# A change to a kernel

A Trainium2 kernel in raw Bass. Each change is traced through the code before it is run; then its result is given, and at the end why.

## The inputs

From the reference program:

~~~python
D_MODEL = 2048
BATCH = 1
SEQ = 256
DEPTH = 1
GRID_W = 64
CTX_LEN = 256
GLA_HEADS = 4
GLA_DK = 128
GLA_DV = 256
GLA_KEY_WIDTH = GLA_HEADS * GLA_DK
GLA_VAL_WIDTH = GLA_HEADS * GLA_DV
GATE_RANK = 16
GATE_TAU = 16.0
CHUNK = 64
FOURIER_GROUPS = 4
FOURIER_GROUP_DIM = 256
FOURIER_WIDTH = FOURIER_GROUPS * FOURIER_GROUP_DIM
N_BRANCHES = 2
D_FF = 4 * D_MODEL
N_MOD = 6
EPS = 1e-6
POS_TEMP = 10000.0
IN_SPLIT_WIDTHS = (GLA_KEY_WIDTH, GLA_KEY_WIDTH, GLA_VAL_WIDTH, GLA_VAL_WIDTH,
                   GATE_RANK, GATE_RANK, FOURIER_WIDTH, N_BRANCHES * D_MODEL)
IN_WIDTH = (2 * GLA_KEY_WIDTH + 2 * GLA_VAL_WIDTH + 2 * GATE_RANK
            + FOURIER_WIDTH + N_BRANCHES * D_MODEL)
HEAD_DIM = 128
D_MIX = D_MODEL
W_A = 6 * HEAD_DIM
W_B = 6 * HEAD_DIM
N_POOL_GROUPS = 4
POOL_WINDOWS = (2, 4, 8, 16)
G_C = HEAD_DIM
W_C = N_POOL_GROUPS * G_C
D_IN_TOT = 3 * W_A + 2 * W_B + W_C
K_SHORT = 3
K_CONFORMER = 31
K_FFN = 3
D_FF_2 = 5632
RMS_EPS = 1e-6
def setup_inputs(seed=0):
    out = dict(first_inputs(seed))
    for name, value in second_inputs(seed + 1).items():
        if name != "x":
            out[name + "_2"] = value
    return out
def setup_inputs(seed=0):
    import zlib
    import numpy as np
    out = dict(_drawn_inputs(seed))
    spreads = {}
    factors = {'ctx': 3.048,
     'c_ctx': 4.659,
     'norm1_g': 2.803,
     'b_lr_f': 7.175,
     'b_lr_b': 8.0,
     'gla_norm_g': 7.379,
     'conv_b_bias_2': 5.937,
     'ln_b_bias_2': 8.0,
     'conv_ffn_bias_2': 6.973,
     'norm2_g': 4.602}
    for name, (base, spread) in spreads.items():
        noise = np.random.default_rng([zlib.crc32(name.encode()), seed]).standard_normal(out[name].shape)
        drawn = base * np.exp(spread * noise) if base else spread * noise
        out[name] = __import__('jax').numpy.asarray(drawn.astype(out[name].dtype))
    for name, factor in factors.items():
        out[name] = (out[name] * factor).astype(out[name].dtype)
    return out
~~~

## The kernel

This version passes the check below. Parts that the changes do not touch are left out, as marked.

~~~python
import concourse.bass as bass
from concourse import mybir
from contextlib import ExitStack
P = 128
D = 2048
NT = 256
KT = D // P
GC = 512
NSLOT = 4
MODS = 6
HEADS, DK, DV = 4, 128, 256
KEYW, VALW, RANK = HEADS * DK, HEADS * DV, 16
# ... lines 13 to 42 left out
LRW = 64
# ... lines 44 to 64 left out
def build(nc, ins, out):
# ... lines 66 to 69 left out
    with ctx:
        def sb(name, shape, dt=f32):
            return ctx.enter_context(nc.sbuf_tensor(name, shape, dt))
        def sem(name):
            return ctx.enter_context(nc.semaphore(name))
        def overlay(hold, nbytes, *tensors):
            made = []
            for group in tensors:
                with ExitStack() as own:
                    made += [own.enter_context(nc.sbuf_tensor(n, s, d)) for n, s, d in group]
            sb(hold, [P, nbytes // 4])
            return made
# ... lines 82 to 95 stand in the diff
        con = sb("con", [P, NCON])
        ones = sb("ones", [P, P])
        rstd = sb("rstd", [P, 2, NT])
        root = sb("root", [P, NT])
        eps = sb("eps", [P, 2])
        posr = sb("posr", [P, 8, 4])
        mpre = sb("mpre", [P, 2, 2, KT])
        mods = sb("mods", [P, 4 * KT])
        a2 = sb("a2", [P, KT])
# ... lines 105 to 111 stand in the diff
            [("lab", [P, 2, KEYW], f32), ("keb", [P, 2, KEYW], f32), ("tq", [P, 2, KEYW], f32),
             ("state", [P, 2, HEADS, DV], f32), ("dft", [P, 2, 2 * NT], f32),
             ("smid", [P, HEADS, DV], f32)],
            [("mh", [P, KT, NT], f32r), ("ml", [P, KT, NT], f32r)],
            [("hf", [P, KT, NT], f32)])
        (xT, kiT, qdT, sT, wlr, lrT, dec, con2, yfh, yfl, xT2) = overlay(
            "region_x", 16384,
            [("xT", [P, KT, NT], f32)],
            [("kiT", [P, HEADS * P], f32), ("qdT", [P, HEADS * P], f32), ("sT", [P, 2, HEADS * P], f32),
             ("wlr", [LRW, KEYW], f32), ("lrT", [LRW, 2 * NT], f32),
# ... lines 122 to 128 stand in the diff
            [("qn", [P, 2, KEYW], f32), ("kn", [P, 2, KEYW], f32), ("vn", [P, 2, VALW], f32),
             ("un", [P, 2, 1024], f32), ("ckn", [P, 2, KEYW], f32), ("cvn", [P, 2, VALW], f32)],
            [("oh", [P, 8, NT], f32r), ("ol", [P, 8, NT], f32r), ("sg", [P, 8, NT], f32),
             ("osb", [P, 2, VALW], f32), ("pbuf", [P, 2, 2 * NT], f32)],
# ... lines 133 to 139 stand in the diff
        sqb = macc[:, :, :].rearrange("p g n -> p (g n)")
        g1b = pbuf[:, :, :].rearrange("p t n -> p (t n)")
        ident = con[:, 0:P]
        fix_w = con[:, P:P + 64].rearrange("p (g t) -> p g t", g=4)
        pair_w = con[:, P + 64:P + 66]
# ... lines 145 to 148 left out
        tiles = lambda ap: ap.rearrange("p (t n) -> p t n", n=NT)
        pcol = lambda name, i=0, n=1: par[:, COL[name] + i:COL[name] + i + n]
        raw_full = [sem(f"raw_full{s}") for s in range(NWIDE)]
        acc_free = [sem(f"acc_free{i}") for i in range(2)]
        names = """hi_n lo_n used mod_used cz_ok c_in par_in con_in x_in ctx_in csig_ok csl_ok cv_ok xt_sb xn_ok ma_ok mo_ok mod_acc macc_n sgm_ok gate_out gate_in0 gate_in1 sg_in
            sq_ok ms_ok rt_ok rs_ok tm_ok t2_ok hi_ok lo_ok mod_a mod_b eps_ok gla_in dft_in mrow_ok
            mT_ps nat_v a_self v_self
            lr_one z_ps ln_ok la_ok cum_ps kexp_ok qexp_ok ke_ok qk_ok qkT_ps qkT_sb sc_ps sc_sb u_ps
            st_ok sm_ok dec_ok o_ok oss_ok ort_ok ons_ok oT_ps ot_ok ohi_ok olo_ok p_ps p_sb y_ps yhi_ok ylo_ok
            x2_sq x2_add x2_ps x2_rt gg_ok u_hi u_lo x4_sq x4_add x4_ps x4_rt x4_s r1_ok x1_ok
# ... lines 159 to 165 stand in the diff
            for i in range(slot, slot + n):
                if PREV[st.k] is not None:
                    c = STREAM[PREV[st.k]]
                    before = STREAM[:PREV[st.k] + 1]
# ... lines 170 to 172 left out
                    elif c == "m":
                        sp.wait_ge(S["mod_acc"], n_mod - EARLY)
                    elif c == "f":
# ... lines 176 to 178 left out
                sp.dma_start(raw_slot(st.k)[:, 0:cols], ins[name][i]).then_inc(raw_full[RING[st.k]], 16)
# ... lines 180 to 188 left out
        def hi_piece(act, st):
            k, j = PIECE[st.p]
            r = st.p % 4
            if j == 0:
                slot_in(act, k)
            if st.p >= 4:
                act.wait_ge(S["used"], st.p - 3)
            nc.scalar.activation(whi[:, r, :], raw_slot(k)[:, 2 * GC * j:2 * GC * (j + 1)], ACT.Copy)\
                .then_inc(S["hi_n"], 1)
            st.p += 1
        def lo_piece(dve, st):
            k, j = PIECE[st.p]
            while EARLY <= st.m < EARLY + LATE and MSLOT[st.m] < k:
                mod_acc(dve, st)
            r = st.p % 4
            dve.wait_ge(S["hi_n"], st.p + 1)
            nc.vector.tensor_tensor(wlo[:, r, :], raw_slot(k)[:, 2 * GC * j:2 * GC * (j + 1)],
                                    whi[:, r, :].bitcast(f32), ALU.subtract).then_inc(S["lo_n"], 1)
            st.p += 1
        def conv_hi(act, st, n=8, met=None):
# ... lines 209 to 211 left out
        def conv_lo(dve, st, n=8, met=None, behind=None):
# ... lines 213 to 217 left out
        def group_done(eng, st):
            eng.wait_ge(S["used"], st.e)
        def feature_piece(pe, st, i, hi, lo, k0, nkt=KT, w=GC):
            r = st.p % 4
            pe.wait_ge(S["lo_n"], st.p + 1)
            for k in range(2 * GC // w):
                kt = k0 + k
                for t in range(w // P):
                    dst = acc[i][:, t * NT:(t + 1) * NT]
                    cols = slice(k * w + t * P, k * w + (t + 1) * P)
                    begin = kt == 0 and t % 2 == 0
                    nc.tensor.matmul(dst, whi[:, r, cols], hi[:, kt, :], start=begin, stop=False,
                                     skip_group_check=True)
                    nc.tensor.matmul(dst, whi[:, r, cols], lo[:, kt, :], start=False, stop=False,
                                     skip_group_check=True)
                    last = nc.tensor.matmul(dst, wlo[:, r, cols], hi[:, kt, :], start=False,
# ... lines 234 to 241 stand in the diff
            pe.wait_ge(S["lo_n"], st.p + 1)
            for k in range(2):
                kt, cols = k0 + k, slice(k * GC, (k + 1) * GC)
                for bank, off, hi, lo, t0 in outs:
                    dst = bank[:, off:off + GC]
# ... lines 247 to 253 stand in the diff
            if st.f[i]:
                pe.wait_ge(acc_free[i], st.f[i])
            st.f[i] += evictions
        def mm_feature(pe, st, i, hi, lo, frees, nkt=KT, w=GC, ready=None, free=None, each=None):
            if free:
                pe.wait_ge(*free)
                st.f[i] += frees
            else:
                acc_wait(pe, st, i, frees)
            for k0 in range(0, nkt, 2 * GC // w):
                if ready and k0 % 4 == 0:
                    ready(k0 // 4)
                if each:
                    each(k0)
                feature_piece(pe, st, i, hi, lo, k0, nkt, w)
        def plain_group(pe, st, i, h, frees, each, between):
            acc_wait(pe, st, i, frees)
# ... lines 271 to 282 left out
        def mm_lr(pe, st, i):
            acc_wait(pe, st, i, 1)
            r = st.p % 4
            pe.wait_ge(S["lo_n"], st.p + 1)
            for kt in range(KT):
                cols = slice(kt * LRW, (kt + 1) * LRW)
# ... lines 289 to 314 left out
        def mod_row(dve, n):
# ... lines 316 to 318 left out
            nc.vector.tensor_copy(mrow[:, :], mp[1][:, n % 2 * GC:(n % 2 + 1) * GC]).then_inc(S["mrow_ok"], 1)
        def mod_out(dve, n):
# ... lines 321 to 323 left out
            bias = par[:, COL["b_mod"] + 4 * g:COL["b_mod"] + 4 * g + 4].rearrange("p (a t) -> p a t", a=1)
            out = mpre[:, :, :, :].rearrange("p v a k -> p v (a k)")[:, :, 4 * g:4 * g + 4]
            nc.vector.tensor_tensor(out, col, bias.to_broadcast([P, 2, 4]), ALU.add).then_inc(S["mo_ok"], 1)
        def mod_acc(dve, st):
# ... lines 328 to 335 left out
            for t in range(4):
                kt, part = 4 * s + t, raw_slot(k)[:, t * GC:(t + 1) * GC]
                if kt == 0:
                    ins = nc.vector.tensor_scalar(macc[:, g % 2, :], part, csl[:, 0:1], None, ALU.mult)
                else:
                    ins = nc.vector.scalar_tensor_tensor(macc[:, g % 2, :], part, csl[:, kt:kt + 1],
                                                         macc[:, g % 2, :], ALU.mult, ALU.add)
                if t < 3:
                    ins.then_inc(S["macc_n"], 1)
                    dve.wait_ge(S["macc_n"], 3 * n + t + 1)
                else:
                    ins.then_inc(S["mod_acc"], 1)
# ... lines 348 to 357 left out
        def late_out(dve, st, bank, p):
            for i, g in enumerate(range(st.t, late_groups(p))):
                dve.wait_ge(S["mT_ps"], 8 + late_groups(p))
                col = bank[:, 16 + 8 * i:24 + 8 * i].rearrange("p (t v) -> p t v", v=2)[:, :, 0:1]
                bias = pcol("b_mod", 4 * (8 + g), 4).rearrange("p (t v) -> p t v", v=1)
                out = mods[:, 4 * g:4 * g + 4].rearrange("p (t v) -> p t v", v=1)
                nc.vector.tensor_tensor(out, col, bias, ALU.add).then_inc(S["mo_ok"], 1)
# ... lines 365 to 375 left out
        F_FFN = [f + 11 + 6 for f in F_OUT2]
        def all_read(eng, counts):
            for i in range(2):
                eng.wait_ge(acc_free[i], counts[i])
# ... lines 380 to 390 left out
        def norm_squares(act, k, src, ready=None):
            for q in range(4):
                n = 4 * k + q
                if n >= 2:
                    act.wait_ge(S["ms_ok"], n - 1)
                if ready:
                    act.wait_ge(S[ready], q + 1)
                nc.scalar.activation(tiles(tmp[:, q % 2, :]), src[:, 4 * q:4 * q + 4, :], ACT.Square)\
                    .then_inc(S["sq_ok"], 1)
        def norm_quad(pe, k, bank, q):
# ... lines 401 to 404 left out
            last.then_inc(S["ms_ok"], 1)
        def norm_sums(pe, k, bank):
            for q in range(4):
                norm_quad(pe, k, bank, q)
        def norm_root(act, k, bank, n=D, e=0):
            act.wait_ge(S["ms_ok"], 4 * k + 4)
            if k:
                act.wait_ge(S["rs_ok"], k)
            nc.scalar.activation(root[:, :], bank[:, 0:NT], ACT.Sqrt, bias=eps[:, e:e + 1],
                                 scale=1.0 / n).then_inc(S["rt_ok"], 1)
        def norm_rstd(dve, k):
            dve.wait_ge(S["rt_ok"], k + 1)
            nc.vector.reciprocal(rstd[:, k % 2, :], root[:, :]).then_inc(S["rs_ok"], 1)
        def rbc(k, n=4):
            return rstd[:, k % 2:k % 2 + 1, :].to_broadcast([P, n, NT])
# ... lines 420 to 438 left out
        def apply_act(act, n0, jobs):
            for i, (hi, src, scale, shift, a, cnt) in enumerate(jobs):
# ... lines 441 to 445 left out
                for t in range(cnt):
                    kt = a + t
                    part = tmp[:, n % 2, t * NT:(t + 1) * NT]
                    last = nc.scalar.activation(part, part if src is None else src[:, kt, :], ACT.Identity,
                                                bias=shift(kt) if shift else 0.0, scale=scale(kt))
# ... lines 451 to 459 left out
        def _(sp):
            st = Turn()
            sp.dma_start(par[:, 0:2 * KT], ins["par"][:, 0:2 * KT]).then_inc(S["c_in"], 16)
            sp.dma_start(posr[:, :, :].rearrange("p k t -> p (k t)"), ins["posr"]).then_inc(S["x_in"], 16)
            sp.dma_start(posc[:, :, :].rearrange("p k t -> p (k t)"), ins["posc"]).then_inc(S["x_in"], 16)
            sp.dma_start(xT[:, :, :].rearrange("p t n -> p (t n)"), ins["xT"]).then_inc(S["x_in"], 16)
            load_mod(sp, st, 4)
            sp.dma_start(ctxT[:, :, :].rearrange("p t n -> p (t n)"), ins["ctxT"]).then_inc(S["ctx_in"], 16)
# ... lines 468 to 502 left out
            for c in range(3):
                pairs = min(4, FT // 4 - 4 * c)
                for p in range(pairs):
                    if c + p == 0:
                        load(sp, st, "w_up_2", FT, 2)
                    load(sp, st, "w_up_2", 4 * (4 * c + p))
                    if c + p == 0:
                        load(sp, st, "w_up_2", FT + 2, 2)
                    else:
# ... lines 512 to 520 stand in the diff
            pool.wait_ge(S["lo_ok"], 7)
            pool.dma_start(wlr[:, :], ins["wlr"]).then_inc(S["gla_in"], 16)
            pool.dma_start(con2[:, :], ins["con2"]).then_inc(S["gla_in"], 16)
            pool.wait_ge(S["nat_v"], 4)
            pool.dma_start(dft[:, :, :], ins["dft"].rearrange("(t p) n -> p t n", p=P))\
                .then_inc(S["dft_in"], 16)
            for f in range(2, FILL):
                pool.wait_ge(acc_free[(f + 1) % 2], F_FILL[(f + 1) % 2] - (FILL - 1 - f) // 2)
                pool.dma_start(gates[f - 2], stage[:, :]).then_inc(S["gate_out"], 16)
            pool.wait_ge(S["gate_out"], 16 * (FILL - 2))
            pool.dma_start(stage[:, :], gates[2]).then_inc(S["gate_in0"], 16)
            pool.wait_ge(S["p_ps"], 4)
            for g in range(2):
                pool.dma_start(sg[:, 4 * g:4 * g + 4, :].rearrange("p t n -> p (t n)"), gates[g])\
# ... lines 535 to 537 left out
            for j in range(2):
                pool.wait_ge(acc_free[j % 2], F_FILL[j % 2] + (3 * j + 1) // 2 + 1)
                pool.dma_start((stage[:, :], g1b)[j], gates[4 + j]).then_inc(S[f"gate_in{j}"], 16)
            pool.wait_ge(acc_free[0], F_FILL[0] + 4)
            pool.dma_start(posc2[:, :, :].rearrange("p k t -> p (k t)"), ins["posc"]).then_inc(S["x_back"], 16)
# ... lines 543 to 548 stand in the diff
            act.dma_start(con[:, :], ins["con"]).then_inc(S["con_in"], 16)
            st = Turn()
            def own(n):
                act.wait_ge(S["a_self"], n)
            act.wait_ge(S["c_in"], 16)
            nc.scalar.activation(csig[:, :, :], pcol("c", 0, 2 * KT).rearrange("p (v k) -> p v k", v=2),
                                 ACT.Sigmoid).then_inc(S["csig_ok"], 1)
            act.wait_ge(S["eps_ok"], 3)
            norm_squares(act, 0, xT, "xt_sb")
            norm_root(act, 0, acc[0])
            act.wait_ge(S["ctx_in"], 16)
            norm_squares(act, 1, ctxT)
# ... lines 561 to 579 left out
            def evict_ctx(i, dst):
                act.wait_ge(S["used"], st.e)
                src = mp[1 - i][:, :].rearrange("p (t n) -> p t n", t=2)
                nc.scalar.activation(dst, src, ACT.Copy).then_inc(acc_free[i], 1)
# ... lines 584 to 594 left out
            nc.scalar.activation(dst[32:32 + RANK], src[32:32 + RANK], ACT.Copy).then_inc(acc_free[0], 1)
            ticks = [0]
            def tick(count):
                for _ in range(count):
# ... lines 599 to 601 left out
                    if j == 7 and f >= 2:
# ... lines 603 to 608 left out
                        else:
                            out.then_inc(acc_free[(f + 1) % 2], 1)
# ... lines 611 to 613 left out
            for m, (src, d, t) in enumerate(SCANS):
# ... lines 615 to 620 left out
                nc.scalar.activation(tq[:, 0, :], tq[:, 0, :], ACT.Exp, scale=-1.0).then_inc(S["a_self"], 1)
                own(a_n + 2)
                a_n += 2
                nc.scalar.activation(tq[:, 0, :], tq[:, 0, :], ACT.Ln, bias=1.0).then_inc(S["ln_ok"], 1)
# ... lines 625 to 631 left out
                if src:
# ... lines 633 to 638 left out
                    for h in range(HEADS):
                        last = nc.scalar.activation(smid[:, h, :], state[:, d, h, :], ACT.Copy,
                                                    scale=dec[:, h, 1:2])
                    last.then_inc(S["sm_ok"], 1)
                tick(T_CUM[m])
                if src:
                    act.wait_ge(S["qkT_ps"], l + 1)
                    nc.scalar.activation(kiT[:, :], mp[0][:, GC:2 * GC], ACT.Copy).then_inc(S["qkT_sb"], 1)
# ... lines 647 to 679 left out
            for j in range(4):
# ... lines 681 to 684 left out
                nc.scalar.activation(tmp[:, 1, :], acc[i][:, :], ACT.Sigmoid).then_inc(acc_free[i], 1)
# ... lines 686 to 689 left out
            for g in range(0, 4):
                C(st)
                i = 1 - g % 2
                act.wait_ge(acc_free[i], F_FILL[i] + 6 + g // 2 + 1)
# ... lines 694 to 704 left out
            def mix_quad(g):
                act.wait_ge(acc_free[g % 2], F_MLP[g % 2] - 1 + g // 2)
# ... lines 707 to 718 left out
            for c in range(0, MLP_CHUNKS):
                for g in range(4):
# ... lines 721 to 723 left out
                    nc.scalar.activation(tmp[:, 0, :], acc[g % 2][:, :], ACT.Relu).then_inc(S["relu_ok"], 1)
# ... lines 725 to 733 left out
            nc.scalar.activation(root[:, :], mp[0][:, 0:NT], ACT.Sqrt, bias=eps[:, 0:1], scale=1.0 / D)\
                .then_inc(S["x4_rt"], 1)
            act.wait_ge(S["x4_s"], 1)
            nc.scalar.activation(root[:, :], sx[:, :], ACT.Sqrt, bias=eps[:, 0:1], scale=1.0 / D)\
                .then_inc(S["x4_rt"], 1)
# ... lines 739 to 742 left out
            nc.scalar.activation(uT[:, 24:30, :], uT[:, 24:30, :], ACT.Sigmoid).then_inc(S["bsig_ok"], 1)
# ... lines 744 to 749 left out
            nc.scalar.activation(mh[:, 0:TA, :], uT[:, 12:12 + TA, :], ACT.Copy).then_inc(S["mxh_ok"], 1)
            act.wait_ge(S["pool_ps"], 1)
            for t in range(TC):
                last = nc.scalar.activation(uT[:, 30 + t, :], mp[0][:, t * NT:(t + 1) * NT], ACT.Copy,
                                            scale=pcol("pool_scale_2", t))
            last.then_inc(S["pool_sb"], 1)
            act.wait_ge(S["pool_sb"], 1)
            nc.scalar.activation(mh[:, TA + TB:KT, :], uT[:, 30:34, :], ACT.Copy).then_inc(S["mxh_ok"], 1)
# ... lines 758 to 764 left out
            for t in range(TB):
                last = nc.scalar.activation(uT[:, 24 + t, :], uT[:, 24 + t, :], ACT.Identity,
                                            bias=pcol("ln_b_bias_2", t), scale=pcol("ln_b_gain_2", t))
# ... lines 768 to 772 left out
            nc.scalar.activation(mh[:, TA:TA + TB, :], uT[:, 24:30, :], ACT.Copy).then_inc(S["mxh_ok"], 1)
            for n in range(4):
                C(st)
                i = 1 - n % 2
                if n < 3:
                    act.wait_ge(acc_free[i], F_U[i] + n // 2 + 1)
# ... lines 779 to 782 left out
                else:
                    group_done(act, st)
                    act.wait_ge(S["yq_ps"], 2)
                    for half in range(2):
                        cols = slice(half * GC, (half + 1) * GC)
                        nc.scalar.activation(tmp[:, 1, cols], acc[i][:, cols], ACT.Square).then_inc(S["y_sq"], 1)
# ... lines 789 to 791 left out
                    act.wait_ge(acc_free[i], F_U[i] + n // 2 + 1)
                if n:
                    act.wait_ge(S["yy_ok"], n)
                for t in range(4):
                    last = nc.scalar.activation(um2[:, t, :], yT[:, 4 * n + t, :], ACT.Square,
                                                scale=pcol("norm_mix_post_2", 4 * n + t))
                last.then_inc(S["gy_sq"], 1)
            for i, (a, n) in enumerate(N2_JOBS):
                act.wait_ge(S["xm_ok"], i + 1)
                for kt in range(a, a + n):
                    last = nc.scalar.activation(hf[:, kt, :], xT2[:, kt, :], ACT.Copy,
                                                scale=pcol("norm_ffn_pre_2", kt))
                last.then_inc(S["hf_ok"], 1)
                act.wait_ge(S["hf_ok"], i + 1)
                nc.scalar.activation(hh[:, a:a + n, :], hf[:, a:a + n, :], ACT.Copy).then_inc(S["fh_ok"], 1)
            act.wait_ge(S["zz_ok"], 1)
            nc.scalar.activation(root[:, :], tmp[:, 0, 0:NT], ACT.Sqrt, bias=eps[:, 0:1], scale=1.0 / D)\
# ... lines 809 to 816 stand in the diff
                        col = 16 * c + 4 * p + t + FT * v
                        last = nc.scalar.activation(
                            up[:, t, :], um[:, t, :], ACT.Identity,
# ... lines 820 to 825 stand in the diff
                            .then_inc(S["gs_ok"], 1)
                    else:
# ... lines 828 to 833 stand in the diff
                for g in range(4):
# ... lines 835 to 847 stand in the diff
            seen = [0]
            def own(ins):
                ins.then_inc(S["v_self"], 1)
                seen[0] += 1
                dve.wait_ge(S["v_self"], seen[0])
            dve.sem_inc(S["tap_ok"], 1)
            nc.vector.memset(ones[:, :], 1.0).then_inc(S["eps_ok"], 1)
            nc.vector.memset(eps[:, 0:1], EPS).then_inc(S["eps_ok"], 1)
            nc.vector.memset(eps[:, 1:2], LN_EPS).then_inc(S["eps_ok"], 1)
            dve.wait_ge(S["csig_ok"], 1)
            dve.wait_ge(S["cz_ok"], 1)
            nc.vector.tensor_tensor(cv[:, :, 0:2], pcol("c", 0, 2 * KT).rearrange("p (v k) -> p k v", v=2),
                                    csig[:, :, :].rearrange("p v k -> p k v"), ALU.mult).then_inc(S["cv_ok"], 1)
            nc.vector.tensor_tensor(csl[:, :], pcol("c", 0, KT), csig[:, 0, :], ALU.mult).then_inc(S["csl_ok"], 1)
# ... lines 862 to 872 left out
            def scaled(v, part):
                dve.wait_ge(S["rs_ok"], v + 1)
                for q in range(4):
                    x = part[:, 4 * q:4 * q + 4, :]
                    nc.vector.tensor_tensor(x, x, rbc(v), ALU.mult).then_inc(S["xn_ok"], 1)
# ... lines 878 to 915 left out
            def evict(i, dst):
                group_done(dve, st)
                src = acc[i][:, :].rearrange("p (t n) -> p t n", t=2)
                nc.vector.tensor_copy(dst, src).then_inc(acc_free[i], 1)
            group_done(dve, st)
            nc.vector.tensor_scalar(qn[:, :, :], acc[0][:, :].rearrange("p (t n) -> p t n", t=2),
                                    float(DK) ** -0.5, None, ALU.mult).then_inc(acc_free[0], 1)
# ... lines 923 to 934 left out
            def tick(count):
                for _ in range(count):
# ... lines 937 to 942 left out
                    elif j == 7 and f < 4:
                        dve.wait_ge(S["sgm_ok"], f - 1)
                        nc.vector.tensor_tensor(stage[:, :], acc[i][:, :], stage[:, :], ALU.mult)\
                            .then_inc(acc_free[i], 1)
            tick(T_FIRST)
            for m, (src, d, t) in enumerate(SCANS):
# ... lines 949 to 974 left out
                if src and d == 0:
                    nc.vector.tensor_copy(osb[:, t, :], mp[0][:, :]).then_inc(S["o_ok"], 1)
# ... lines 977 to 1133 left out
            for g in range(0, 2):
                for b in range(2):
                    if g + b:
                        C(4)
                        for kt in range(16 * (2 * g + b - 1) // 3, 16 * (2 * g + b) // 3):
                            nc.vector.scalar_tensor_tensor(xT2[:, kt, :], xT2[:, kt, :], pcol("final_norm_g", kt),
                                                           rstd[:, 0, :], ALU.mult, ALU.mult).then_inc(S["x1_ok"], 1)
# ... lines 1141 to 1144 left out
            def tap(i, sh):
# ... lines 1146 to 1148 left out
                if sh == KCONV:
                    dve.wait_ge(S["tap_ok"], done + KCONV + 1)
                    ins = nc.vector.tensor_tensor(tile(24), cacc[:, 0, :], cacc[:, 1, :], ALU.add)
                else:
# ... lines 1153 to 1155 left out
                    if sh == 0:
                        ins = nc.vector.tensor_scalar(part, x, w, par[:, ds(COL["conv_b_bias_2"] + i, 1)],
                                                      ALU.mult, ALU.add)
                    elif sh == 1:
                        nc.vector.memset(cacc[:, 1, 0:1], 0.0)
                        ins = nc.vector.tensor_scalar(part, x[:, 0:NT - 1], w, None, ALU.mult)
                    else:
                        ins = nc.vector.scalar_tensor_tensor(part, x[:, 0:NT - sh], w, part, ALU.mult, ALU.add)
                ins.then_inc(S["tap_ok"], 1)
            def taps(g, n0):
                piece = [0]
                def add():
# ... lines 1168 to 1252 left out
            for n in range(4):
# ... lines 1254 to 1258 left out
                nc.vector.tensor_copy(yT[:, 4 * n:4 * n + 4, :], tiles(acc[i][:, :])).then_inc(acc_free[i], 1)
                dve.wait_ge(acc_free[i], F_U[i] + n // 2 + 1)
# ... lines 1261 to 1271 left out
            for i, (a, n) in enumerate(N2_JOBS):
# ... lines 1273 to 1277 left out
                last.then_inc(S["xm_ok"], 1)
# ... lines 1279 to 1281 left out
            fold(yy, um2, False, "yy_ok")
            for i, (a, n) in enumerate(N2_JOBS):
                dve.wait_ge(S["fh_ok"], i + 1)
                nc.vector.tensor_tensor(hl[:, a:a + n, :], hf[:, a:a + n, :], hh[:, a:a + n, :].bitcast(f32),
                                        ALU.subtract).then_inc(S["fl_ok"], 1)
            dve.wait_ge(S["zz_ps"], 1)
            r, z = rstd[:, 0, :], tmp[:, 0, 0:NT]
            own(nc.vector.tensor_tensor(z, mp[1][:, GC:GC + NT], r, ALU.mult))
            own(nc.vector.scalar_tensor_tensor(z, mp[1][:, 0:NT], 2.0, z, ALU.mult, ALU.add))
            own(nc.vector.tensor_tensor(z, z, r, ALU.mult))
            nc.vector.tensor_tensor(z, z, sx[:, :], ALU.add).then_inc(S["zz_ok"], 1)
            dve.wait_ge(S["zz_rt"], 1)
# ... lines 1294 to 1307 stand in the diff
                        for t in range(4):
                            col = COL["conv_ffn_w_2"] + 2 * FT * (2 - sh) + 16 * c + 4 * p + t + FT * v
                            y = up[:, t, sh:NT]
                            last = nc.vector.scalar_tensor_tensor(
                                y, um[:, t, 0:NT - sh], par[:, ds(col, 1)], y,
                                ALU.mult, ALU.add)
                        if sh == 1:
# ... lines 1315 to 1320 stand in the diff
                            .then_inc(S["gu_ok"], 1)
                    else:
                        dve.wait_ge(S["gu_ok"], n + 1)
                        dve.wait_ge(S["cd_ok"], 2 * n + 2)
                        nc.vector.tensor_tensor(tiles(tmp[:, 1, :]), up1[:, :, :], up2[:, :, :], ALU.mult)\
                            .then_inc(S["gm_ok"], 1)
                        dve.wait_ge(S["fhi_ok"], n + 1)
# ... lines 1328 to 1339 stand in the diff
                    ffn_pair(st, c, p, 4 * c + p)
# ... lines 1341 to 1368 stand in the diff
            pe.wait_ge(S["cv_ok"], 1)
            pe.wait_ge(S["eps_ok"], 3)
            pe.wait_ge(S["con_in"], 16)
            for n in range(2):
                for s in range(4):
                    mod_slot(pe, st)
                    norm_quad(pe, n, (acc[0], mp[0])[n], s)
# ... lines 1376 to 1378 left out
            for i, evictions in ((0, 1), (1, 2)):
                acc_wait(pe, st, i, evictions)
# ... lines 1381 to 1406 left out
            for i in range(2):
                acc_wait(pe, st, i, 2)
                for k0 in range(0, KT, 2):
                    token_piece(pe, st, i, k0, mp[1 - i])
                    if i == 1 and k0 == 2:
                        pe.wait_ge(acc_free[0], st.f[0])
# ... lines 1413 to 1415 left out
            def tick(count):
                for _ in range(count):
# ... lines 1418 to 1420 left out
                    if j == 0:
                        acc_wait(pe, st, i, 1)
# ... lines 1423 to 1430 left out
            for i in range(2):
                pe.wait_ge(acc_free[i], evicted[i])
            stc = 0
            for m, (src, d, t) in enumerate(SCANS):
# ... lines 1435 to 1460 left out
                if src:
# ... lines 1462 to 1469 left out
                    for h in range(HEADS):
                        cols = slice(h * P, (h + 1) * P)
# ... lines 1472 to 1535 left out
            for j in range(4):
                for n, (hi, lo, nkt) in enumerate(((hh, hl, KT), (yfh, yfl, 8), (oh, ol, 8))):
                    if j == 0 and n == 2:
                        pe.wait_ge(S["olo_ok"], 2)
                    mm_feature(pe, st, (3 * j + n + 1) % 2, hi, lo, 1, nkt=nkt,
                               ready=None if j + n else o_turned)
# ... lines 1542 to 1552 left out
            def n2_ready(k0):
                pe.wait_ge(S["lo_ok"], 9 + (k0 // 2 if k0 < 4 else 1 + k0 // 4))
            for c in range(0, MLP_CHUNKS):
# ... lines 1556 to 1560 left out
                for g in range(4):
                    mm_feature(pe, st, g % 2, mh, ml, 1, free=(S["rsq_ok"], 4 * c + g + 3) if g < 2 else None,
                               ready=(lambda s: pe.wait_ge(S["hid_ok"], 4 * c + s + 1)) if g == 0 else None)
# ... lines 1564 to 1566 left out
            def u_ready(q):
                pe.wait_ge(S["u_lo"], q + 1)
                if q == 3:
                    pe.wait_ge(S["x4_add"], 6)
                    ones_sum(pe, mp[0][:, 0:NT], tmp[:, 0, :], True, True)
                    ones_sum(pe, mp[0][:, GC:GC + NT], stage[:, :], True, True).then_inc(S["x4_ps"], 1)
# ... lines 1573 to 1583 left out
            pe.wait_ge(S["x4_rt"], 2)
# ... lines 1585 to 1607 left out
            def hf_each(kt):
                for i, (a, n) in enumerate(N2_JOBS):
                    if kt == a:
                        pe.wait_ge(S["hf_ok"], i + 1)
            def zz_sums(s):
                if s == 3:
                    for k, total, sem in ((0, xy, "xy_ok"), (1, yy, "yy_ok")):
# ... lines 1615 to 1620 left out
            def split(s):
                pe.wait_ge(S["fl_ok"], 2 + s)
            def ffn(st, c, pairs, slots):
                for p in range(pairs):
                    for v in range(2):
# ... lines 1626 to 1648 stand in the diff
    same = (t[:, None] // HALF) == (t[None, :] // HALF)
    s, q = t[:, None], t[None, :]
    tau = np.float32(1 / 16)
    con = np.zeros((P, NCON), np.float32)
    con[:, P + 64:P + 66] = np.arange(P)[:, None] % 32 == np.arange(2)
    con[:, 0:P] = np.eye(P)
    con2 = np.zeros((P, 6 * P + 4), np.float32)
# ... lines 1656 to 1674 left out
    posc = lay(np.concatenate([np.sin(ec), np.cos(ec)], -1).astype(np.float32))
    return {"con": con, "con2": con2, "dft": dft, "posr": posr, "posc": posc}
def slots(w, width=GC):
# ... lines 1678 to 1680 left out
def kernel(**inputs):
# ... lines 1682 to 1685 left out
    arrays = dict(constants())
# ... lines 1687 to 1689 left out
    for name in ("w_mod", "w_fourier_out", "w_gla_out", "w_out", "w_mlp_in", "w_mlp_out", "w_out_2", "w_up_2",
                 "w_down_2"):
        arrays[name] = slots(w[name])
    win = w["w_in"]
    arrays["w_in"] = slots(np.concatenate([win[:, C_K:C_GOUT], win[:, C_Q:C_K], win[:, C_U:C_GFFT],
                                           win[:, C_GOUT:C_LR], win[:, C_GFFT:]], 1))
    lr = np.zeros((D, LRW), np.float32)
    lr[:, 0:RANK], lr[:, 32:32 + RANK] = win[:, C_LR:C_LR + RANK], win[:, C_LR + RANK:C_U]
    arrays["w_lr_in"] = lr.reshape(KT, P, LRW).transpose(1, 0, 2).reshape(1, P, KT * LRW)
    wlr = np.zeros((LRW, KEYW), np.float32)
    for d, part in enumerate("fb"):
        wlr[32 * d:32 * d + RANK] = w["w_lr_" + part]
        wlr[32 * d + RANK] = x["b_lr_" + part][0]
    arrays["wlr"] = wlr
    win2 = w["w_in_2"]
# ... lines 1705 to 1710 stand in the diff
    ins = {k: nc.dram_tensor(f"in_{k}", a.shape, mybir.dt.from_np(a.dtype), kind="ExternalInput").ap()
           for k, a in arrays.items()}
    out = nc.dram_tensor("out", (NT, D), mybir.dt.float32, kind="ExternalOutput").ap()
    build(nc, ins, out)
    r = run(nc, [{f"in_{k}": a for k, a in arrays.items()}], core_ids=[0])
    return r.results[0]["out"].reshape(1, NT, D)
~~~

## The check

Each version is built for the chip and then run in the instruction-level simulator with its race detector on. The run must end, and the outputs must be finite and agree with the reference within bounds. A version can fail by a data race, a semaphore race, a deadlock, NaN or inf, wrong values, a read of memory that it has not written, or a refusal by the build. The simulator fills memory that was never written with NaN and refuses most reads of bytes that still belong to an earlier tile.

## Change 1, to the kernel above

~~~diff
--- before.py
+++ after.py
@@ -82,14 +82,13 @@
         raw = sb("raw", [P, NSLOT, 4 * GC])
         whi = sb("whi", [P, 4, 2 * GC], f32r)
         wlo = sb("wlo", [P, 4, 2 * GC], f32r)
-        hh = sb("hh", [P, KT, NT], f32r)
-        hl = sb("hl", [P, KT, NT], f32r)
         tmp = sb("tmp", [P, 2, 4 * NT])
-        (mrow, cv, posc, macc, stage, _, posc2) = overlay(
+        (mrow, cv, posc, macc, stage, _, posc2, post) = overlay(
             "region_s", 8192,
             [("mrow", [P, GC], f32), ("cv", [P, KT, 32], f32), ("posc", [P, 8, 64], f32)],
             [("macc", [P, 2, GC], f32), ("stage", [P, 4 * NT], f32)],
-            [("hold_macc", [P, 2, GC], f32), ("posc2", [P, 8, 64], f32)])
+            [("hold_macc", [P, 2, GC], f32), ("posc2", [P, 8, 64], f32)],
+            [("post", [P, D], f32)])
         csl = sb("csl", [P, KT])
         pw = sb("pw", [P, TC, P])
         par = sb("par", [P, NPARAM])
@@ -105,7 +104,10 @@
         gg = sb("gg", [P, KT])
         fixed = sb("fixed", [P, 4, 16])
         oss = sb("oss", [P, 2, 2 * HEADS])
-        sx = sb("sx", [P, NT])
+        (hh, hl, xN, gN) = overlay(
+            "region_h", 32768,
+            [("hh", [P, KT, NT], f32r), ("hl", [P, KT, NT], f32r)],
+            [("xN", [P, 2, D], f32), ("gN", [P, 2, D], f32)])
         (ch, cl, lab, keb, tq, state, dft, smid, mh, ml, hf) = overlay(
             "region_a", 32768,
             [("ch", [P, KT, NT], f32r), ("cl", [P, KT, NT], f32r)],
@@ -122,7 +124,7 @@
              ("dec", [P, HEADS, 2], f32), ("con2", [P, 6 * P + 4], f32)],
             [("yfh", [P, 8, NT], f32r), ("yfl", [P, 8, NT], f32r)],
             [("xT2", [P, KT, NT], f32)])
-        (ctxT, csig, raw2, qn, kn, vn, un, ckn, cvn, oh, ol, sg, osb, pbuf, uT, cacc, yT, up1, up2, um1, um2, xy, yy, outn) = overlay(
+        (ctxT, csig, raw2, qn, kn, vn, un, ckn, cvn, oh, ol, sg, osb, pbuf, uT, cacc, yT, up1, up2, um1, um2, xy, yy, yN) = overlay(
             "region_b", 36864,
             [("ctxT", [P, KT, NT], f32),
              ("csig", [P, 2, KT], f32), ("raw2", [P, NWIDE - NSLOT, 4 * GC], f32)],
@@ -133,7 +135,9 @@
             [("uT", [P, UT, NT], f32), ("cacc", [P, 2, NT], f32)],
             [("yT", [P, KT, NT], f32), ("up1", [P, 4, NT], f32), ("up2", [P, 4, NT], f32),
              ("um1", [P, 4, NT], f32), ("um2", [P, 4, NT], f32), ("xy", [P, 2 * NT], f32), ("yy", [P, 2 * NT], f32)],
-            [("outn", [P, 2, D], f32)])
+            [("yN", [P, 2, D], f32)])
+        sx = sb("sx", [P, NT])
+        fss = sb("fss", [P, 3, 2, 4])
         gates = nc.dram_tensor("gates", [6, P, 4 * NT], f32, kind="Internal").ap()
         acc = [ctx.enter_context(nc.psum_tensor(f"acc{i}", [P, 4 * NT], f32)) for i in range(2)]
         mp = [ctx.enter_context(nc.psum_tensor(f"mp{i}", [P, 4 * NT], f32)) for i in range(2)]
@@ -159,7 +163,7 @@
             mt_ok mhi_ok mlo_ok x_back relu_ok rsq_ok hhi_ok hid_ok
             bsig_ok tap_ok a_ok mxh_ok mxl_ok pooled_ok pool_ps pool_sb pw_in ln_d ln_sq ln_ps ln_rt
             ln_z ln_sg vt_ok ct_ok cd_ok gs_ok gm_ok fhi_ok fid_ok gate_ok tap2_ok gu_ok f_used y_sq yq_ps y_rt gy_sq xy_ok yy_ok zz_ps zz_ok zz_rt
-            xm_ok hf_ok fh_ok fl_ok out_ps out_sb stored""".split()
+            xm_ok hf_ok fh_ok fl_ok post_in xt_ps xn_sb yf_sq gn_ok ss_ok ss_rt out_ok stored""".split()
         S = {n: sem(n) for n in names}
         block = ctx.enter_context(nc.Block())
         def load(sp, st, name, slot, n=4, cols=4 * GC):
@@ -234,8 +238,8 @@
                                             stop=kt == nkt - 1, skip_group_check=True)
             last.then_inc(S["used"], 1)
             st.p += 1
-        def token_piece(pe, st, i, k0, ctx_bank):
-            outs = [(acc[i], 0, hh, hl, 0), (acc[i], GC, hh, hl, P)]
+        def token_piece(pe, st, i, k0, ctx_bank, both=(hh, hl), nkt=KT):
+            outs = [(acc[i], 0, *both, 0), (acc[i], GC, *both, P)]
             if ctx_bank:
                 outs += [(ctx_bank, 0, ch, cl, 0), (ctx_bank, GC, ch, cl, P)]
             r = st.p % 4
@@ -247,7 +251,7 @@
                     nc.tensor.matmul(dst, hi[:, kt, t0:t0 + P], whi[:, r, cols], start=kt == 0, stop=False)
                     nc.tensor.matmul(dst, hi[:, kt, t0:t0 + P], wlo[:, r, cols], start=False, stop=False)
                     last = nc.tensor.matmul(dst, lo[:, kt, t0:t0 + P], whi[:, r, cols], start=False,
-                                            stop=kt == KT - 1)
+                                            stop=kt == nkt - 1)
             last.then_inc(S["used"], 1)
             st.p += 1
         def acc_wait(pe, st, i, evictions):
@@ -512,9 +516,12 @@
                         load(sp, st, "w_up_2", 4 * (FT // 4 + 4 * c + p))
                 for g in range(4):
                     load(sp, st, "w_down_2", 11 * g + 4 * c, pairs)
-            sp.wait_ge(S["out_sb"], 4)
-            sp.dma_start(out.rearrange("(t p) d -> p t d", p=P), outn[:, :, :]).then_inc(S["stored"], 16)
-            sp.wait_ge(S["stored"], 16)
+            for n in range(8):
+                t, g = n // 4, n % 4
+                sp.wait_ge(S["out_ok"], n + 1)
+                sp.dma_start(out[t * P:(t + 1) * P, g * GC:(g + 1) * GC], gN[:, t, g * GC:(g + 1) * GC])\
+                    .then_inc(S["stored"], 16)
+            sp.wait_ge(S["stored"], 128)
         @block.gpsimd
         def _(pool):
             nc.gpsimd.memset(cv[:, :, :], 0.0).then_inc(S["cz_ok"], 1)
@@ -543,6 +550,8 @@
             pool.wait_ge(acc_free[1], F_FILL[1] + 6)
             pool.dma_start(xT2[:, :, :].rearrange("p t n -> p (t n)"), ins["xT"]).then_inc(S["x_back"], 16)
             pool.dma_start(pw[:, :, :].rearrange("p g d -> p (g d)"), ins["pool_w_2"]).then_inc(S["pw_in"], 16)
+            pool.wait_ge(S["x4_rt"], 1)
+            pool.dma_start(post[:, :], ins["post"]).then_inc(S["post_in"], 16)
         @block.scalar
         def _(act):
             act.dma_start(par[:, 2 * KT:NPARAM], ins["par"][:, 2 * KT:NPARAM]).then_inc(S["par_in"], 16)
@@ -809,8 +818,13 @@
                 .then_inc(S["zz_rt"], 1)
             def ffn_pair(st, c, p, n):
                 for v in range(2):
+                    if n + v == 1:
+                        C(st, 7, met=8)
+                    elif n:
+                        st.e += 8
                     if n + v:
-                        C(st)
+                        group_done(act, st)
+                        hi_piece(act, st)
                     act.wait_ge(acc_free[v], F_OUT2[v] + n + 2 * c + 1)
                     up, um = ((up1, um1), (up2, um2))[v]
                     for t in range(4):
@@ -820,6 +834,8 @@
                             bias=par[:, ds(COL["conv_ffn_bias_2"] + col, 1)],
                             scale=par[:, ds(COL["conv_ffn_w_2"] + 4 * FT + col, 1)])
                     last.then_inc(S["ct_ok"], 1)
+                    if n + v:
+                        hi_piece(act, st)
                     act.wait_ge(S["cd_ok"], 2 * n + v + 1)
                     if v == 0:
                         nc.scalar.activation(tiles(tmp[:, 0, :]), up1[:, :, :], ACT.Sigmoid)\
@@ -828,6 +844,8 @@
                         act.wait_ge(S["gm_ok"], n + 1)
                         nc.scalar.activation(mh[:, 4 * p:4 * p + 4, :], tiles(tmp[:, 1, :]), ACT.Copy)\
                             .then_inc(S["fhi_ok"], 1)
+                    if n + v:
+                        C(st, 6, met=0)
             for c in range(0, 2):
                 for p in range(4):
                     ffn_pair(st, c, p, 4 * c + p)
@@ -835,13 +853,26 @@
                     C(st)
             for p in range(3):
                 ffn_pair(st, 2, p, 8 + p)
+            def squares(g):
+                act.wait_ge(acc_free[g % 2], F_FFN[g % 2] - 1 + g // 2)
+                if g >= 2:
+                    act.wait_ge(S["yf_sq"], g - 1)
+                for t in range(2):
+                    last = nc.scalar.activation(tmp[:, g % 2, t * GC:(t + 1) * GC], yN[:, t, g * GC:(g + 1) * GC], ACT.Square,
+                                                accum_out=fss[:, 0, t, g:g + 1])
+                last.then_inc(S["yf_sq"], 1)
             for g in range(4):
                 C(st, 6)
-            all_read(act, F_FFN)
-            norm_squares(act, 2, yT)
-            act.wait_ge(S["ms_ok"], 12)
-            nc.scalar.activation(root[:, :], mp[0][:, 0:NT], ACT.Sqrt, bias=eps[:, 0:1], scale=1.0 / D)\
-                .then_inc(S["rt_ok"], 1)
+                if g:
+                    squares(g - 1)
+                act.wait_ge(S["xt_ps"], g + 1)
+                nc.scalar.activation(xN[:, :, g * GC:(g + 1) * GC],
+                                     mp[g % 2][:, :].rearrange("p (t n) -> p t n", t=2), ACT.Copy)\
+                    .then_inc(S["xn_sb"], 1)
+            squares(3)
+            act.wait_ge(S["ss_ok"], 1)
+            nc.scalar.activation(fss[:, 2, :, 0], fss[:, 1, :, 0], ACT.Sqrt, bias=eps[:, 0:1], scale=1.0 / D)\
+                .then_inc(S["ss_rt"], 1)
         @block.vector
         def _(dve):
             st = Turn()
@@ -1294,14 +1325,19 @@
             own(nc.vector.reciprocal(rstd[:, 1, :], root[:, :]))
             def ffn_pair(st, c, p, n):
                 for v in range(2):
+                    if n + v == 1:
+                        C(7, met=8)
+                    elif n:
+                        st.e += 8
                     if n + v:
-                        C()
                         group_done(dve, st)
                     else:
                         dve.wait_ge(S["f_used"], 4)
                     up, um = ((up1, um1), (up2, um2))[v]
                     nc.vector.tensor_tensor(um[:, :, :], tiles(acc[v][:, :]), rbc(1), ALU.mult)\
                         .then_inc(acc_free[v], 1)
+                    if n + v:
+                        lo_piece(dve, st)
                     dve.wait_ge(acc_free[v], F_OUT2[v] + n + 2 * c + 1)
                     dve.wait_ge(S["ct_ok"], 2 * n + v + 1)
                     for sh in (1, 2):
@@ -1315,6 +1351,8 @@
                             last.then_inc(S["tap2_ok"], 1)
                             dve.wait_ge(S["tap2_ok"], 2 * n + v + 1)
                     last.then_inc(S["cd_ok"], 1)
+                    if n + v:
+                        lo_piece(dve, st)
                     if v == 0:
                         dve.wait_ge(S["gs_ok"], n + 1)
                         nc.vector.tensor_tensor(up1[:, :, :], up1[:, :, :], tiles(tmp[:, 0, :]), ALU.mult)\
@@ -1328,12 +1366,15 @@
                         nc.vector.tensor_tensor(ml[:, 4 * p:4 * p + 4, :], tiles(tmp[:, 1, :]),
                                                 mh[:, 4 * p:4 * p + 4, :].bitcast(f32), ALU.subtract)\
                             .then_inc(S["fid_ok"], 1)
-            def down_add(g, n):
-                y = yT[:, 4 * g:4 * g + 4, :]
-                if n < 4:
-                    ins = nc.vector.tensor_copy(y, tiles(acc[g % 2][:, :]))
+                    if n + v:
+                        C(6, met=0)
+            def down_add(c, g):
+                y = yN[:, :, g * GC:(g + 1) * GC]
+                src = acc[g % 2][:, :].rearrange("p (t n) -> p t n", t=2)
+                if c == 0:
+                    ins = nc.vector.tensor_copy(y, src)
                 else:
-                    ins = nc.vector.tensor_tensor(y, tiles(acc[g % 2][:, :]), y, ALU.add)
+                    ins = nc.vector.tensor_tensor(y, src, y, ALU.add)
                 ins.then_inc(acc_free[g % 2], 1)
             for c in range(0, 2):
                 for p in range(4):
@@ -1341,28 +1382,32 @@
                 for g in range(4):
                     C()
                     group_done(dve, st)
-                    down_add(g, 4 * c + g)
+                    down_add(c, g)
             for p in range(3):
                 ffn_pair(st, 2, p, 8 + p)
+            dve.wait_ge(S["post_in"], 16)
             for g in range(4):
                 C(6)
                 group_done(dve, st)
-                down_add(g, 8 + g)
-            all_read(dve, F_FFN)
-            dve.wait_ge(S["rt_ok"], 3)
-            own(nc.vector.reciprocal(rstd[:, 0, :], root[:, :]))
-            for q in range(4):
-                own(nc.vector.tensor_tensor(tiles(tmp[:, q % 2, :]), yT[:, 4 * q:4 * q + 4, :], rbc(0), ALU.mult))
-                for t in range(4):
-                    x = xT2[:, 4 * q + t, :]
-                    last = nc.vector.scalar_tensor_tensor(x, tmp[:, q % 2, t * NT:(t + 1) * NT],
-                                                          pcol("norm_ffn_post_2", 4 * q + t), x, ALU.mult, ALU.add)
-                last.then_inc(S["vt_ok"], 1)
-            for q in range(4):
-                dve.wait_ge(S["out_ps"], q + 1)
-                nc.vector.tensor_copy(outn[:, :, 4 * q * P:(4 * q + 4) * P],
-                                      mp[q % 2][:, :].rearrange("p (t n) -> p t n", t=2))\
-                    .then_inc(S["out_sb"], 1)
+                cols = slice(g * GC, (g + 1) * GC)
+                y = yN[:, :, cols]
+                nc.vector.tensor_tensor(y, acc[g % 2][:, :].rearrange("p (t n) -> p t n", t=2), y, ALU.add)\
+                    .then_inc(acc_free[g % 2], 1)
+                dve.wait_ge(acc_free[g % 2], F_FFN[g % 2] - 1 + g // 2)
+                nc.vector.tensor_tensor(gN[:, :, cols], y,
+                                        post[:, cols].rearrange("p (a n) -> p a n", a=1).to_broadcast([P, 2, GC]),
+                                        ALU.mult).then_inc(S["gn_ok"], 1)
+            dve.wait_ge(S["yf_sq"], 4)
+            nc.vector.tensor_reduce(fss[:, 1, :, 0], fss[:, 0, :, :], mybir.AxisListType.X, ALU.add)\
+                .then_inc(S["ss_ok"], 1)
+            dve.wait_ge(S["ss_rt"], 1)
+            own(nc.vector.reciprocal(fss[:, 1, :, 1], fss[:, 2, :, 0]))
+            dve.wait_ge(S["gn_ok"], 4)
+            dve.wait_ge(S["xn_sb"], 4)
+            for n in range(8):
+                t, cols = n // 4, slice(n % 4 * GC, (n % 4 + 1) * GC)
+                nc.vector.scalar_tensor_tensor(gN[:, t, cols], gN[:, t, cols], fss[:, 1, t, 1:2], xN[:, t, cols],
+                                               ALU.mult, ALU.add).then_inc(S["out_ok"], 1)
         @block.tensor
         def _(pe):
             st = Turn()
@@ -1626,23 +1671,24 @@
                         if c + p + v:
                             mm_feature(pe, st, v, hh, hl, 1, ready=split if c + p == 0 else None)
                 for g in range(4):
-                    mm_feature(pe, st, g % 2, mh, ml, 1, nkt=4 * slots,
-                               ready=(lambda s: pe.wait_ge(S["fid_ok"], 4 * c + s + 1)) if g == 0 else None)
-            for c in range(0, 2):
-                ffn(st, c, 4, 4)
-            ffn(st, 2, 3, 3)
-            norm_sums(pe, 2, mp[0])
-            for q in range(4):
-                pe.wait_ge(S["vt_ok"], q + 1)
+                    acc_wait(pe, st, g % 2, 1)
+                    for k0 in range(0, 4 * slots, 2):
+                        if g == 0 and k0 % 4 == 0:
+                            pe.wait_ge(S["fid_ok"], 4 * c + k0 // 4 + 1)
+                        token_piece(pe, st, g % 2, k0, None, (mh, ml), 4 * slots)
+                        if c == 2 and k0 == 4:
+                            x_turn(g)
+            def x_turn(q):
                 if q >= 2:
-                    pe.wait_ge(S["out_sb"], q - 1)
-                elif q == 0:
-                    pe.wait_ge(S["rt_ok"], 3)
+                    pe.wait_ge(S["xn_sb"], q - 1)
                 for t in range(2):
                     for f in range(4):
                         last = nc.tensor.transpose(mp[q % 2][:, t * GC + f * P:t * GC + (f + 1) * P],
                                                    xT2[:, 4 * q + f, t * P:(t + 1) * P], ident)
-                last.then_inc(S["out_ps"], 1)
+                last.then_inc(S["xt_ps"], 1)
+            for c in range(0, 2):
+                ffn(st, c, 4, 4)
+            ffn(st, 2, 3, 3)
 def constants():
     import numpy as np
     t = np.arange(P)
@@ -1705,6 +1751,7 @@
     arrays["w_in_2"] = np.concatenate([slots(win2[:, C2_B:]), slots(win2[:, 0:4 * GC]),
                                        slots(win2[:, 4 * GC:C2_B], NT)])
     arrays["pool_w_2"] = x["pool_w_2"].reshape(TC, P, P).transpose(1, 0, 2).reshape(P, TC * P)
+    arrays["post"] = np.broadcast_to(x["norm_ffn_post_2"].reshape(1, D), (P, D))
     arrays["par"] = np.concatenate([x[name].reshape(n, P) for name, n in PROWS]).T
     arrays = {k: np.ascontiguousarray(a) for k, a in arrays.items()}
     nc = bacc.Bacc("TRN2", target_bir_lowering=False, num_devices=1)
~~~

### Trace

1. The diff, in order.
- Buffers: `hh`/`hl` move into `region_h` (32768 bytes) with `xN`, `gN`. `post` joins `region_s`, `yN` replaces `outn` in `region_b`, `sx` moves, `fss` is new.
- Semaphores: `post_in xt_ps xn_sb yf_sq gn_ok ss_ok ss_rt out_ok` replace `out_ps out_sb`.
- `token_piece` takes `both` and `nkt`.
- SP stores eight blocks on `stored`. Pool loads `post` after `x4_rt`.
- ScalarE and VectorE: `ffn_pair` spreads weight conversions around the eviction (`C(7, met=8)`, single pieces, `C(6, met=0)`). The tail works token-major with `squares`, `gN`, `fss`.
- TensorE: the down groups use `token_piece`, with `x_turn(g)` at `c == 2`. The old norm sums and final transposes go.
- Host: `post` is a broadcast row.

2. Space. `hh` and `hl` are 16·256·4 = 16384 bytes each, and `xN` and `gN` are 2·2048·4 = 16384 each, so 32768 holds both groups. `post` is 8192 in 8192. `yN` is 16384 in 36864. `fss` adds 96 bytes. Growth is negligible.

3. Do the overlays meet live data? `xN` lies on `hh`, `gN` on `hl`. ScalarE writes `xN` after `xt_ps`, which follows the last up matmul on TensorE; the Trainium skill's tensor-engine page states that MATMULs complete in program order. VectorE writes `gN` after `group_done` for a down group, later than every `hl` read. `yN` lies exactly on `yT`'s bytes; `up1` begins at 16384, clear of it. The last printed `yT` readers are the mix-norm squares, whose results feed `yy` before the FFN. Closed.

4. `post` overlays `stage`, `macc`, `posc2`. Its DMA waits `x4_rt >= 1`. `ones_sum(... stage ...)` precedes `x4_ps`, and the ScalarE root follows that. Later uses of `stage` or `sqb` in left-out lines cannot be seen; no printed line shows one. VectorE waits `post_in` at 16 before reading.

5. Tail values. `accum_out` puts per-block square sums in `fss[:, 0, t, g]`. The reduce gives two sums, the root uses `1/D` and eps, and the reciprocal goes to `fss[:, 1, :, 1]`. The result is `y·post·r + x`, token-major. `stored` gets 8·16 = 128. VectorE waits `gn_ok` 4 and `xn_sb` 4 before the last loop. `x_turn(2)` waits `xn_sb` 1 before reusing `mp[0]`. Operands are legal: the one PSUM input per VectorE op is `acc`. Closed.

6. Conversion counts. `hi_piece` for index p has `act.wait_ge(S["used"], st.p - 3)`, and `lo_piece` waits `hi_n` p+1. `met` appears to be what is added to `st.e`, since `C(7, met=8)` stands for one 8-piece group and `C(6, met=0)` for pieces ahead. The bodies of `conv_hi` and `conv_lo` are left out.
How far ahead is conversion when the FFN begins? Call it L pieces. The load puts `load(sp, st, "w_up_2", FT, 2)` first: two slots, four pieces, before the raw group. The ring has four places.

7. First trips. At n=0, v=1, `C(7, met=8)` leaves p = L+7, e = 8, then `group_done`. TensorE needs all eight pieces, so L must be at least 1. With L = 4, p = 11 there, and the next `hi_piece` waits for 11−3 = 8, just what `group_done` gave. The second (index 12) waits for 9, and `C(6)` runs indices 13 to 18, the last waiting for 15. At n=1, v=0, e = 16 and index 19 waits for 16. The pattern fits L = 4 exactly.

8. Can these waits lock within the up groups? While v=1 is being finished, TensorE fills bank 0, already evicted. The second piece needs one matmul piece of the next group, whose `lo` pieces exist. ScalarE's `ct_ok` needs VectorE's eviction, which stands ahead of VectorE's first `lo_piece`. No cycle.

9. Chunks 0 and 1, down groups of eight pieces. Let B be the count at which the last up group ends. After the last pair p = B+11: B+3 at `group_done`, then 1+1+6. Index B+10 waits for B+7, so TensorE does pieces of g=0, whose `fid_ok` values were posted before `C(6)`. Then VectorE's `C()` for g=0 takes p to B+19, and index B+18 waits for B+15. Pieces B+8 to B+15 are g=1, on bank 1, which is free. g=0 may then be evicted. For g=1, the last wait is B+23, inside g=2 on bank 0, evicted by then. Closed.

10. Chunk 2, down groups of `4 * slots` = 12 k tiles, six pieces. Does the same lead still fit? p is again B+11 after n=10, v=1. Groups: g=0 is B..B+5, g=1 is B+6..B+11, g=2 is B+12..B+17. The last `C(6, met=0)` waits for B+7, inside g=1, on free bank 1. That passes.
Next is the g=0 trip: VectorE runs `C(6)` and only then `group_done` and the add that increments `acc_free[0]`. The six pieces are B+11 to B+16. Index B+16 needs `hi_n` B+17, and ScalarE's `hi_piece` for it waits `used >= B+13`. That requires piece B+12, the first of g=2. TensorE reaches g=2 through `acc_wait(pe, st, 0, 1)`, which waits for the eviction of g=0 from bank 0.

11. So VectorE waits for ScalarE's conversion, ScalarE for TensorE's g=2, and TensorE for VectorE's g=0 eviction. Could an end-of-stream cap spare it? 24 pieces remain after B and the trip stops at 17, so such a cap is not reached. The old code entered with p = B+4, and its `C(6)` ended at B+10, needing only B+6; the added lead of seven pieces makes the difference. With general L, the last wait is L+9, so L at most 3 would escape.

12. The cycle follows on every schedule once L = 4, which the load order, the ring of four and the fit in step 7 all point to, though the lines that convert those first pieces are left out. No other fault was found; the riskiest unclosed point otherwise is the `post` overlay. The forecast is a hang at the first down group of the last chunk.

Verdict before the run: it deadlocks (chance of passing: 27 in 100).

### Result

The version deadlocked.

~~~text
DeadlockException: Deadlock detected!
simulate(): machine quiescent with 12 timeline(s) still parked — deadlock:
  Core 0: DVE waits for ACT, ACT waits for PE, PE waits for DVE.
  Core 0: DVE is stuck at I-7017 (TensorTensor, kernel.py:209): hi_n (Sem108) is 615 and must be >= 616. ACT I-3260 (Activation, kernel.py:200) would add 1, but ACT is stuck at it; 189 more instructions would add to it.
  Core 0: ACT is stuck at I-3260 (Activation, kernel.py:200): used (Sem110) is 611 and must be >= 612. PE I-23622 (Matmult, kernel.py:253) would add 1, but comes 12 instructions after I-23610, where PE is stuck; 193 more instructions would add to it.
  Core 0: PE is stuck at I-23610 (EventSemaphore, just before kernel.py:251): fid_ok (Sem223) is 3 and must be >= 4. DVE I-7035 (TensorTensor, kernel.py:1366) would add 1, but comes 13 
~~~

## Trying a fix

PE waits for fid_ok 4, so it stands at `k0 == 12` of chunk 0's first down group: six pieces past the last up group, which ended at 611 - 6 = 605. ACT's index 615 is therefore 605 + 10 and needs `used` 612. DVE waits for that piece before it posts fid_ok 4 (the message is cut there). Steps 7 and 9 expect 605 + 3 at that point. The excess seven come from `if n + v == 1`, true at n=0, v=1 and again at n=1, v=0, so `C(7, met=8)` runs twice. The start-up trip must run once, on both engines. This confirms a lead of four, so step 10's separate cycle in chunk 2 remains: index B+16 needs B+13. The first trip there must stop one piece earlier.

~~~diff
--- before.py
+++ after.py
@@ -819,5 +819,5 @@
             def ffn_pair(st, c, p, n):
                 for v in range(2):
-                    if n + v == 1:
+                    if n == 0 and v == 1:
                         C(st, 7, met=8)
                     elif n:
@@ -863,5 +863,5 @@
                 last.then_inc(S["yf_sq"], 1)
             for g in range(4):
-                C(st, 6)
+                C(st, 6 if g else 5, met=6)
                 if g:
                     squares(g - 1)
@@ -1326,5 +1326,5 @@
             def ffn_pair(st, c, p, n):
                 for v in range(2):
-                    if n + v == 1:
+                    if n == 0 and v == 1:
                         C(7, met=8)
                     elif n:
@@ -1388,5 +1388,5 @@
             dve.wait_ge(S["post_in"], 16)
             for g in range(4):
-                C(6)
+                C(6 if g else 5, met=6)
                 group_done(dve, st)
                 cols = slice(g * GC, (g + 1) * GC)
~~~

Each up group now starts its single pieces at its end plus 3, needing only pieces the next bank can supply. In chunk 2 the g=0 trip ends at index B+15, which needs B+12, the end of g=1; the g=1 trip needs B+18, the end of g=2. The last trips have two pieces left, likely capped in left-out `C` lines, as the old lead also needed. The `post` overlay over `stage` and `macc` remains the main unseen risk, and the counts weigh towards a pass. Chance of passing: 80 in 100.

The patched version passed the check.

The run confirms that both hunk pairs together pass, on the simulator, not on a chip; neither was tested alone. The patch cures the twice-run start-up trip and gives up one piece of early conversion in the last chunk. "The first trip there must stop one piece earlier" is too strong: five pieces in the last pair's closing `C(6, met=0)`, on both engines, would also serve. The cap on the last trips is a guess at left-out lines.

## Why change 1 failed

The deciding rule, from the code, is that piece p waits for `used` p−3, so no conversion may need a matmul that waits on work behind it: `fid_ok` or a bank's eviction. Before the change, one `C()` per up group kept the lead at four, and the six-piece trips fitted it. A chip would hang too: the Trainium skill's page on hangs names unsatisfiable semaphore waits as a cause.

The trace in hindsight. The outcome was reached by a wrong cause: step 10's last-chunk cycle, where the run stopped in chunk 0.

- Step 7, "At n=1, v=0, e = 16 and index 19 waits for 16": it omits a second `C(7, met=8)`, covering 19 to 25. `group_done` comes at p=26.
- Step 8, "The second piece needs one matmul piece of the next group": from n=1, v=0 on it needs all eight, and the first piece already needs seven; after the last pair of a chunk those are down pieces that wait on `fid_ok`, so "No cycle" fails there.
- Step 9, "B+3 at `group_done`": B+10. The `fid_ok` posts do stand before `C(6)`, but index B+10 is not in `C(6)`: it is the first single piece, ahead of the fourth `fid_ok`. "Closed" is false.
- Step 10, "p is again B+11": B+18 by this code (not run). The last `C(6, met=0)` would then wait for B+14, inside g=2, so "That passes" is false too.
- Step 11, "the added lead of seven pieces": fourteen by this code, so "L at most 3 would escape" falls too (not run).
- Step 12, "a hang at the first down group of the last chunk": the first chunk's.

L = 4 was inferred, since the lines that set it are left out; B+10 as the first single piece fits it. By the code, step 10's fault is real once the condition is corrected, though no run showed it; the patched version lacks it, through the five-piece trip at g=0.

To carry over. When a change to a loop over two indices runs a one-time step under a test on their sum, list every index pair that meets it, and recompute the conversion lead at each change of group kind or size. Check it against every wait of the matmuls it needs, on the current pair's result or on a bank's eviction.
